# Moving the gated-activation and residual reloads of the FFN down-projection from the sync queue to the scalar queue, in smaller pieces, and reordering the vector engine's last combines and tail weight splits

A Trainium2 kernel in raw Bass, reviewed for correctness before it was run.

## The reference

~~~python
import math
import jax, jax.numpy as jnp
from jax import lax
import numpy as np
D_MODEL = 2048
BATCH = 1
SEQ = 512
DEPTH = 1
DEC_BATCH = 8
DEC_SEQ = 8
PAST_LEN = 4096
PAGE_SIZE = 128
MIX_WIDTH = D_MODEL
GLA_WIDTH = MIX_WIDTH // 2
SSD_WIDTH = MIX_WIDTH - GLA_WIDTH
GLA_HEADS = 4
GLA_HEAD_V = GLA_WIDTH // GLA_HEADS
GLA_HEAD_K = GLA_HEAD_V // 2
GLA_KDIM = GLA_HEADS * GLA_HEAD_K
GLA_LOWRANK = 16
GLA_GATE_NORMALIZER = 16.0
SSD_HEADDIM = 64
SSD_HEADS = SSD_WIDTH // SSD_HEADDIM
SSD_STATE = 128
SSD_GROUPS = 2
SSD_HPG = SSD_HEADS // SSD_GROUPS
SSD_CONV = 4
SSD_CONV_CH = SSD_WIDTH + 2 * SSD_GROUPS * SSD_STATE
FFN_DIM = 5632
FFN_CONV = 3
CHUNK = 64
EPS = 1e-6
IN_SIZES = (GLA_KDIM, GLA_KDIM, GLA_WIDTH, GLA_WIDTH, GLA_LOWRANK,
            SSD_WIDTH, SSD_CONV_CH, SSD_HEADS)
IN_COLS = sum(IN_SIZES)
kernel_name = "hymba_gla_ssd_convffn_step"
def _rmsnorm(x, w):
    xf = x.astype(jnp.float32)
    y = xf * lax.rsqrt(jnp.mean(xf * xf, axis=-1, keepdims=True) + EPS)
    return (y * w.astype(jnp.float32)).astype(x.dtype)
def _causal_dwconv(x, buf, w, b):
    width = w.shape[0]
    L = x.shape[1]
    xp = jnp.concatenate([buf.astype(x.dtype), x], axis=1)
    out = b + sum(xp[:, j:j + L] * w[j] for j in range(width))
    return out, xp[:, xp.shape[1] - (width - 1):]
def _to_chunks(a, c):
    B, L = a.shape[:2]
    return jnp.moveaxis(a.reshape((B, L // c, c) + a.shape[2:]), 1, 0)
def _from_chunks(a):
    n, B, c = a.shape[:3]
    return jnp.moveaxis(a, 0, 1).reshape((B, n * c) + a.shape[3:])
def _gla_chunked(q, k, v, lg, s0):
    L = q.shape[1]
    c = math.gcd(L, CHUNK)
    causal = jnp.tril(jnp.ones((c, c), dtype=bool))[None, :, :, None, None]
    def step(S, inp):
        qc, kc, vc, gc = inp
        b = jnp.cumsum(gc, axis=1)
        o_inter = jnp.einsum('bthk,bhkv->bthv', qc * jnp.exp(b), S)
        diff = b[:, :, None] - b[:, None, :]
        dec = jnp.exp(jnp.where(causal, diff, -jnp.inf))
        att = jnp.einsum('bthk,btshk,bshk->bhts', qc, dec, kc)
        o_intra = jnp.einsum('bhts,bshv->bthv', att, vc)
        b_last = b[:, -1]
        k_dec = kc * jnp.exp(b_last[:, None] - b)
        S_new = jnp.exp(b_last)[..., None] * S + jnp.einsum('bshk,bshv->bhkv', k_dec, vc)
        return S_new, o_inter + o_intra
    S, o = lax.scan(step, s0, tuple(_to_chunks(a, c) for a in (q, k, v, lg)))
    return _from_chunks(o), S
def _ssd_chunked(x, dt, la, Bm, Cm, h0):
    L = x.shape[1]
    c = math.gcd(L, CHUNK)
    causal = jnp.tril(jnp.ones((c, c), dtype=bool))[None, :, :, None, None]
    def step(h, inp):
        xc, dtc, lac, bc, cc = inp
        cum = jnp.cumsum(lac, axis=1)
        y_inter = jnp.einsum('btgn,bghpn->btghp', cc, h) * jnp.exp(cum)[..., None]
        diff = cum[:, :, None] - cum[:, None, :]
        dec = jnp.exp(jnp.where(causal, diff, -jnp.inf))
        cb = jnp.einsum('btgn,bsgn->btsg', cc, bc)
        y_intra = jnp.einsum('btsg,btsgh,bsgh,bsghp->btghp', cb, dec, dtc, xc)
        last = cum[:, -1]
        wdec = jnp.exp(last[:, None] - cum) * dtc
        h_new = jnp.exp(last)[..., None, None] * h + jnp.einsum('bsgh,bsgn,bsghp->bghpn', wdec, bc, xc)
        return h_new, y_inter + y_intra
    h, y = lax.scan(step, h0, tuple(_to_chunks(a, c) for a in (x, dt, la, Bm, Cm)))
    return _from_chunks(y), h
def _mixer(xn, s_gla, s_ssd, s_conv, p):
    B, L, _ = xn.shape
    f32 = jnp.float32
    proj = xn @ p['w_in']
    split_pts = np.cumsum(IN_SIZES)[:-1].tolist()
    q, k, v, g, lr, z, xbc, dtr = jnp.split(proj, split_pts, axis=-1)
    q = q.reshape(B, L, GLA_HEADS, GLA_HEAD_K).astype(f32) * (GLA_HEAD_K ** -0.5)
    k = k.reshape(B, L, GLA_HEADS, GLA_HEAD_K).astype(f32)
    v = v.reshape(B, L, GLA_HEADS, GLA_HEAD_V).astype(f32)
    lg = jax.nn.log_sigmoid((lr @ p['gla_w_gate2'] + p['gla_b_gate']).astype(f32)) / GLA_GATE_NORMALIZER
    lg = lg.reshape(B, L, GLA_HEADS, GLA_HEAD_K)
    o, S = _gla_chunked(q, k, v, lg, s_gla.astype(f32))
    o = _rmsnorm(o, p['gla_norm']) * jax.nn.silu(g.reshape(B, L, GLA_HEADS, GLA_HEAD_V).astype(f32))
    o_gla = o.reshape(B, L, GLA_WIDTH)
    xbc, conv_new = _causal_dwconv(xbc, s_conv, p['ssd_conv_w'], p['ssd_conv_b'])
    xbc = jax.nn.silu(xbc)
    xs, Bm, Cm = jnp.split(xbc, [SSD_WIDTH, SSD_WIDTH + SSD_GROUPS * SSD_STATE], axis=-1)
    xs = xs.reshape(B, L, SSD_GROUPS, SSD_HPG, SSD_HEADDIM).astype(f32)
    Bm = Bm.reshape(B, L, SSD_GROUPS, SSD_STATE).astype(f32)
    Cm = Cm.reshape(B, L, SSD_GROUPS, SSD_STATE).astype(f32)
    dt = jax.nn.softplus(dtr.astype(f32) + p['ssd_dt_bias'].astype(f32)).reshape(B, L, SSD_GROUPS, SSD_HPG)
    A = -jnp.exp(p['ssd_A_log'].astype(f32)).reshape(SSD_GROUPS, SSD_HPG)
    h0 = s_ssd.astype(f32).reshape(B, SSD_GROUPS, SSD_HPG, SSD_HEADDIM, SSD_STATE)
    y, h = _ssd_chunked(xs, dt, dt * A, Bm, Cm, h0)
    y = y + p['ssd_D'].astype(f32).reshape(SSD_GROUPS, SSD_HPG)[..., None] * xs
    y = y.reshape(B, L, SSD_GROUPS, SSD_WIDTH // SSD_GROUPS) * jax.nn.silu(
        z.reshape(B, L, SSD_GROUPS, SSD_WIDTH // SSD_GROUPS).astype(f32))
    y = _rmsnorm(y, p['ssd_norm'].reshape(SSD_GROUPS, SSD_WIDTH // SSD_GROUPS)).reshape(B, L, SSD_WIDTH)
    mix = jnp.concatenate([o_gla, y], axis=-1).astype(xn.dtype) @ p['w_out']
    h = h.reshape(B, SSD_HEADS, SSD_HEADDIM, SSD_STATE)
    return mix, S.astype(xn.dtype), h.astype(xn.dtype), conv_new.astype(xn.dtype)
def _conv_ffn(xn, s_ffn, p):
    u = xn @ p['ffn_w_in']
    u, buf = _causal_dwconv(u, s_ffn, p['ffn_conv_w'], p['ffn_conv_b'])
    a, b = jnp.split(u, 2, axis=-1)
    return (jax.nn.silu(a) * b) @ p['ffn_w_out'], buf.astype(xn.dtype)
def _layer(x, s_gla, s_ssd, s_conv, s_ffn, p):
    xn = _rmsnorm(x, p['n_mix_pre'])
    mix, g_new, h_new, c_new = _mixer(xn, s_gla, s_ssd, s_conv, p)
    x = x + _rmsnorm(mix, p['n_mix_post'])
    xn = _rmsnorm(x, p['n_ffn_pre'])
    f, f_new = _conv_ffn(xn, s_ffn, p)
    x = x + _rmsnorm(f, p['n_ffn_post'])
    return x, g_new, h_new, c_new, f_new
def setup_inputs(seed: int = 0) -> dict:
    key = jax.random.key(seed)
    ks = jax.random.split(key, 26)
    nrm = jax.random.normal
    f32 = jnp.float32
    dt = jnp.exp(jax.random.uniform(ks[16], (DEPTH, SSD_HEADS), f32,
                                    minval=math.log(1e-3), maxval=math.log(1e-1)))
    return {
        'x_prompt': nrm(ks[0], (BATCH, SEQ, D_MODEL), f32),
        'x_sample': nrm(ks[1], (DEC_BATCH, DEC_SEQ, D_MODEL), f32),
        'state_gla': 0.5 * nrm(ks[2], (DEPTH, DEC_BATCH, GLA_HEADS, GLA_HEAD_K, GLA_HEAD_V), f32),
        'state_ssd': 0.5 * nrm(ks[3], (DEPTH, DEC_BATCH, SSD_HEADS, SSD_HEADDIM, SSD_STATE), f32),
        'state_ssd_conv': nrm(ks[4], (DEPTH, DEC_BATCH, SSD_CONV - 1, SSD_CONV_CH), f32),
        'state_ffn_conv': nrm(ks[5], (DEPTH, DEC_BATCH, FFN_CONV - 1, 2 * FFN_DIM), f32),
        'norm_mix_pre': 1.0 + 0.02 * nrm(ks[6], (DEPTH, D_MODEL), f32),
        'norm_mix_post': 1.0 + 0.02 * nrm(ks[7], (DEPTH, D_MODEL), f32),
        'norm_ffn_pre': 1.0 + 0.02 * nrm(ks[8], (DEPTH, D_MODEL), f32),
        'norm_ffn_post': 1.0 + 0.02 * nrm(ks[9], (DEPTH, D_MODEL), f32),
        'w_in': nrm(ks[10], (DEPTH, D_MODEL, IN_COLS), f32) * D_MODEL ** -0.5,
        'gla_w_gate2': nrm(ks[11], (DEPTH, GLA_LOWRANK, GLA_KDIM), f32) * GLA_LOWRANK ** -0.5,
        'gla_b_gate': 0.1 * nrm(ks[12], (DEPTH, GLA_KDIM), f32),
        'gla_norm': 1.0 + 0.02 * nrm(ks[13], (DEPTH, GLA_HEAD_V), f32),
        'ssd_conv_w': nrm(ks[14], (DEPTH, SSD_CONV, SSD_CONV_CH), f32) * SSD_CONV ** -0.5,
        'ssd_conv_b': 0.01 * nrm(ks[15], (DEPTH, SSD_CONV_CH), f32),
        'ssd_dt_bias': dt + jnp.log(-jnp.expm1(-dt)),
        'ssd_A_log': jnp.log(jax.random.uniform(ks[17], (DEPTH, SSD_HEADS), f32, minval=1.0, maxval=16.0)),
        'ssd_D': 1.0 + 0.1 * nrm(ks[18], (DEPTH, SSD_HEADS), f32),
        'ssd_norm': 1.0 + 0.02 * nrm(ks[19], (DEPTH, SSD_WIDTH), f32),
        'w_out': nrm(ks[20], (DEPTH, MIX_WIDTH, D_MODEL), f32) * MIX_WIDTH ** -0.5,
        'ffn_w_in': nrm(ks[21], (DEPTH, D_MODEL, 2 * FFN_DIM), f32) * D_MODEL ** -0.5,
        'ffn_conv_w': nrm(ks[22], (DEPTH, FFN_CONV, 2 * FFN_DIM), f32) * FFN_CONV ** -0.5,
        'ffn_conv_b': 0.01 * nrm(ks[23], (DEPTH, 2 * FFN_DIM), f32),
        'ffn_w_out': nrm(ks[24], (DEPTH, FFN_DIM, D_MODEL), f32) * FFN_DIM ** -0.5,
    }
def reference(x_prompt, x_sample, state_gla, state_ssd, state_ssd_conv, state_ffn_conv,
              norm_mix_pre, norm_mix_post, norm_ffn_pre, norm_ffn_post, w_in,
              gla_w_gate2, gla_b_gate, gla_norm, ssd_conv_w, ssd_conv_b, ssd_dt_bias,
              ssd_A_log, ssd_D, ssd_norm, w_out, ffn_w_in, ffn_conv_w, ffn_conv_b, ffn_w_out):
    dt_ = x_prompt.dtype
    xp, xs = x_prompt, x_sample
    gp, hp, cp, fp = [], [], [], []
    gs, hs, cs, fs = [], [], [], []
    for l in range(DEPTH):
        p = dict(n_mix_pre=norm_mix_pre[l], n_mix_post=norm_mix_post[l],
                 n_ffn_pre=norm_ffn_pre[l], n_ffn_post=norm_ffn_post[l], w_in=w_in[l],
                 gla_w_gate2=gla_w_gate2[l], gla_b_gate=gla_b_gate[l], gla_norm=gla_norm[l],
                 ssd_conv_w=ssd_conv_w[l], ssd_conv_b=ssd_conv_b[l], ssd_dt_bias=ssd_dt_bias[l],
                 ssd_A_log=ssd_A_log[l], ssd_D=ssd_D[l], ssd_norm=ssd_norm[l], w_out=w_out[l],
                 ffn_w_in=ffn_w_in[l], ffn_conv_w=ffn_conv_w[l], ffn_conv_b=ffn_conv_b[l],
                 ffn_w_out=ffn_w_out[l])
        B = xp.shape[0]
        xp, g1, h1, c1, f1 = _layer(
            xp,
            jnp.zeros((B, GLA_HEADS, GLA_HEAD_K, GLA_HEAD_V), dt_),
            jnp.zeros((B, SSD_HEADS, SSD_HEADDIM, SSD_STATE), dt_),
            jnp.zeros((B, SSD_CONV - 1, SSD_CONV_CH), dt_),
            jnp.zeros((B, FFN_CONV - 1, 2 * FFN_DIM), dt_),
            p)
        xs, g2, h2, c2, f2 = _layer(xs, state_gla[l], state_ssd[l], state_ssd_conv[l],
                                    state_ffn_conv[l], p)
        gp.append(g1); hp.append(h1); cp.append(c1); fp.append(f1)
        gs.append(g2); hs.append(h2); cs.append(c2); fs.append(f2)
    return (xp, xs,
            jnp.stack(gp), jnp.stack(hp), jnp.stack(cp), jnp.stack(fp),
            jnp.stack(gs), jnp.stack(hs), jnp.stack(cs), jnp.stack(fs))
_drawn_inputs = setup_inputs
def setup_inputs(seed=0):
    import zlib
    import numpy as np
    out = dict(_drawn_inputs(seed))
    spreads = {}
    factors = {'norm_mix_post': 3.426,
     'norm_ffn_pre': 2.787,
     'norm_ffn_post': 4.818,
     'gla_norm': 6.457,
     'ssd_conv_b': 3.058,
     'ssd_norm': 3.988,
     'ffn_conv_b': 6.87}
    for name, (base, spread) in spreads.items():
        noise = np.random.default_rng([zlib.crc32(name.encode()), seed]).standard_normal(out[name].shape)
        drawn = base * np.exp(spread * noise) if base else spread * noise
        out[name] = __import__('jax').numpy.asarray(drawn.astype(out[name].dtype))
    for name, factor in factors.items():
        out[name] = (out[name] * factor).astype(out[name].dtype)
    return out
~~~

## The kernel before

This version passed the check below.

Parts that the change does not touch are left out, as marked.

~~~python
from contextlib import ExitStack
import numpy as np
import concourse.bass as bass
from concourse import mybir
F32 = mybir.dt.float32
F32R = mybir.dt.float32r
U8 = mybir.dt.uint8
ALU = mybir.AluOpType
ACT = mybir.ActivationFunctionType
P = 128
D = 2048
SEQ, BATCHES, DEC = 512, 8, 8
SMP = BATCHES * DEC
T = SEQ + SMP
KT = D // P
GH, GK, GV = 4, 128, 256
RANK = 16
SH, SD, SN, SG = 16, 64, 128, 2
SC = 4
F = 5632
FT = F // P
FC = 3
EPS = 1e-6
GATE_NORM = 16.0
CH = 128
NC = SEQ // CH
HALF = T // 2
LEVELS = [CH >> (i + 1) for i in range(7)]
PAIR_TILES, PAIR_UNITS = 2, 4
IN_PAIRS = 22
OUT_PAIRS = KT // 2
# ... lines 32 to 34 left out
BLOCKS = FT // 2
RING = 4
KP = KT // 2
UP_UNITS = KP // 2
STD = 4
W_UNIT0 = FFN_UNIT0 + STD * UP_UNITS
WUNITS = (FT - STD) * UP_UNITS
DOWN_UNIT0 = W_UNIT0 + WUNITS
DOWN_KP, DOWN_PAIRS = FT // 2 - 1, KT // 2
WINDOWS = ((2, 3, 4, 3, 5, 4), (2, 3, 5, 3, 4, 4), (2, 3, 4, 5, 4, 3), (2, 4, 4, 5, 3, 3), (3, 4, 4, 4, 3, 3),
           (3, 3, 5, 4, 3, 3), (4, 4, 3, 5, 3, 2), (4, 4, 4, 4, 5))
PASSES = [(r, j, sum(WINDOWS[j][:r]), sum(WINDOWS[j][:r + 1])) for r in range(6) for j in range(DOWN_PAIRS)
          if r < len(WINDOWS[j])]
STEPS = [(p, kp) for p, (r, j, first, stop) in enumerate(PASSES) for kp in range(first, stop)]
FIRST_STEP = [sum(q < p for q, kp in STEPS) for p in range(len(PASSES))]
END_STEP = [sum(q <= p for q, kp in STEPS) - 1 for p in range(len(PASSES))]
LAST_USE = [max(i for i, (p, kp) in enumerate(STEPS) if kp == k) for k in range(DOWN_KP)]
DOWN_UNITS = len(STEPS) // 2
ALL_UNITS = WUNITS + DOWN_UNITS
TAIL_UNIT0 = DOWN_UNIT0 + DOWN_UNITS
TAIL_UNITS = 4
UNITS = TAIL_UNIT0 + TAIL_UNITS
G_SLOTS = 5
LAST_PASS = [max(p for p, (r, i, first, stop) in enumerate(PASSES) if i == j) for j in range(DOWN_PAIRS)]
LAST_TILES = (14, 15) + tuple(range(14))
BY_VE = (len(PASSES) - 2, len(PASSES) - 1)
STAGED = [p for p, (r, j, first, stop) in enumerate(PASSES) if r and p not in BY_VE]
# ... lines 62 to 64 left out
PRODUCTS = ((A11, B11), (A12, B21), (S2, T2), (S3, T3), (S1, T1), (S4, B22), (A22, T4))
DOWN_PRODUCTS = ((A11, G11), (A12, G21), (S2, G2), (S3, G3), (S1, G1), (S4, G22), (A22, G4))
M_AT = (0, 2, 3, 1, 5, 6, 4)
M_SPLIT = 4
LAST_STD = (0, 1, 2, 3, 4, 5, 6, 7, 12, 13, 14, 15, 8, 9, 10, 11)
STD_FREES = (1, 5, 10, 12)
LAST_UNITS = (1, 2, 0, 3)
XBC_TILES = 12
N_TILE0 = 1 + XBC_TILES
BESIDE = 32
Z_N, Q_N, K_N, G_N, V_N, G2_N = 0, 8, 12, 16, 18, 26
GAP_TR, GAP_STEP, GAP_SMP, GAP_YNORM = 0, 5, 21, 31
GAP_GATE, GAP_ATT, GAP_V, GAP_KD, GAP_CHUNK, GAP_GSMP = 32, 37, 38, 53, 56, 60
LATE_B = 2 * BESIDE - 1 - GAP_GSMP
COL = {}
# ... lines 80 to 86 left out
NVEC = _n
MASK_TRI, MASK_TRI_S = 8, 9
VE_ADDS = ((7, 11, 15), (3, 7, 11, 14, 15))
POOL_SUMS, VE_SUMS = (1, 3, 4, 6, 7, 9, 10, 12), (5, 8, 11, 13, 14)
PADW = SC - 1 + SEQ + BATCHES * (SC - 1 + DEC)
CONVW = PADW - (SC - 1)
FPADW = FC - 1 + SEQ + BATCHES * (FC - 1 + DEC)
FCONVW = FPADW - (FC - 1)
SAMPLE_STEPS = (0, 5, 6, 7)
def att_base(s):
    return GH * s + sum(t < s for t in SAMPLE_STEPS)
def build(nc, xT, weights, vecs, ident_d, masks_d, gate2, sconv_in, fconv_in, fvec_d, gla_in,
          ssdT_in, ssd_in, yT, gla_p, ssd_p, sconv_out, fconv_out, gla_s, ssd_s):
    y_spill = nc.dram_tensor("y_spill", [2, 8, P, T], F32, kind="Internal").ap()
    spill = nc.dram_tensor("spill", [BESIDE, P, T], F32, kind="Internal").ap()
    h_spill = nc.dram_tensor("h_spill", [KT, P, T], F32, kind="Internal").ap()
    g_spill = nc.dram_tensor("g_spill", [FT, P, T], F32, kind="Internal").ap()
    with ExitStack() as ctx:
        def sb(name, shape, dt=F32):
            return ctx.enter_context(nc.sbuf_tensor(name, shape, dt))
        def sem(name):
            return ctx.enter_context(nc.semaphore(name))
# ... lines 109 to 116 left out
        with nc.sbuf_tensor("x_flat", [P, 2 * KT, T], F32) as x_flat:
            pass
        with nc.sbuf_tensor("ops_a", [P, 2 * KT * T], F32R) as ops_a:
# ... lines 120 to 126 left out
        with nc.sbuf_tensor("smalls", [P, 2448], F32) as smalls:
            pass
        with nc.sbuf_tensor("ops_c", [P, 2448], F32R) as ops_c:
# ... lines 130 to 133 left out
        with nc.sbuf_tensor("misc", [P, T], F32) as misc:
# ... lines 135 to 139 left out
        with nc.sbuf_tensor("arena", [P, 16768], F32) as arena:
            pass
        with nc.sbuf_tensor("ops_b", [P, 16768], F32R) as ops_b:
# ... lines 143 to 148 left out
        with nc.sbuf_tensor("tail", [P, 4736], F32) as tail:
            pass
        with nc.sbuf_tensor("w_third", [P, 4736], F32R) as w_third:
# ... lines 152 to 154 left out
        psum_proj = ctx.enter_context(nc.psum_tensor("psum_proj", [P, 4, 512], F32))
        work = ctx.enter_context(nc.psum_tensor("psum_work", [P, 4, 512], F32))
# ... lines 157 to 163 left out
        GQ, GKK, GB, GE = A(0, 2304), A(2304, 2304), A(4608, 2304), A(6912, 2304)
# ... lines 165 to 173 left out
        S = TL(3712, 1024).rearrange("p (h v) -> p h v", h=GH)
# ... lines 175 to 183 left out
        XC = A(0, 6912).rearrange("p (n t) -> p n t", n=12)
# ... lines 185 to 187 left out
        W = A(13312, 2048).rearrange("p (h t) -> p h t", h=SH)
# ... lines 189 to 217 left out
        XF = x_flat[:].rearrange("p n t -> p (n t)")
# ... lines 219 to 268 left out
        def g_low_part(kp):
            at = 4032 * (kp % G_SLOTS) + 2016
            return ops_c[:, 0:2016] if kp % G_SLOTS == 4 else ops_a[:, at:at + 2016]
        def g_sums(kp):
            at = 4032 * (kp % G_SLOTS) + 2016
            return m_stage[:] if kp == 0 else smalls[:, 0:2016] if kp % G_SLOTS == 4 else XF[:, at:at + 2016]
# ... lines 275 to 279 left out
        H_FIRST = 10
# ... lines 281 to 329 left out
        sconv_st = sem("sconv_st")
        block_in = [sem("block_in%d" % i) for i in range(4)]
        squared, h_squared, msum_mm, mroot = (sem(n) for n in ("squared", "h_squared", "msum_mm", "mroot"))
        h_st, ffn_in, st_hi = (sem(n) for n in ("h_st", "ffn_in", "st_hi"))
# ... lines 334 to 336 left out
        ws_ready, whs_ready, wl_ready = (sem(n) for n in ("ws_ready", "whs_ready", "wl_ready"))
        part_out, g_st = sem("part_out"), sem("g_st")
        h_back, y_st = sem("h_back"), sem("y_st")
        block_in.append(sem("block_in4"))
        m_acc = [sem("m_acc0"), sem("m_acc1")]
        block = ctx.enter_context(nc.Block())
# ... lines 343 to 356 left out
        def product_done(p, q):
            if q == 6 and END_STEP[p] % 2:
                return units_done, DOWN_UNIT0 + END_STEP[p] // 2 + 1
            return tile_mm, DOWN_MM0 + sum(6 + (END_STEP[i] % 2 == 0) for i in range(p)) + q + 1
        def product_out(p, q):
            if p in BY_VE:
                return taken, DOWN_TAKEN0 + 7 * BY_VE.index(p) + q + 1
            return part_out, FT - STD + 7 * p + q + 1
        def accumulated(p):
            return [16 * (STAGED.index(i) + 1) for i in STAGED if i <= p and PASSES[i][1] == PASSES[p][1]][-1]
        HALF_TILES = 4
# ... lines 368 to 372 left out
        UP_TAKEN0 = STD_TAKEN0 + 2 * STD
        DOWN_TAKEN0 = UP_TAKEN0 + 6 * (FT - STD)
        LAST_TAKEN0 = DOWN_TAKEN0 + 7 * len(BY_VE)
        FREE_MM0 = HALF_TILES
        UP_MM0 = FREE_MM0 + len(STD_FREES)
        DOWN_MM0 = UP_MM0 + 6 * (FT - STD)
        LAST_MM0 = DOWN_MM0 + sum(6 + (s % 2 == 0) for s in END_STEP)
        def kp_landed(slot, times):
            return block_in[slot], (48, 48, 48, 96, 0)[slot] + 16 * times
        def up_taken(g):
            return UP_TAKEN0 + 6 * (g - STD)
        def up_mm(g):
            return UP_MM0 + 6 * (g - STD)
        X_OPS0, G_OPS0 = 2 * KT, 2 * KT + KP
        def freed(kp):
            if kp == 0:
                return WUNITS - 14
            if kp < 4:
                return WUNITS - 4 + kp // 2
            if kp == 4:
                return WUNITS + 2
            return WUNITS + LAST_USE[kp - G_SLOTS] // 2
        made = [WUNITS - 8, WUNITS - 2, WUNITS + 3, WUNITS + 6, WUNITS + 9]
        for _kp in range(5, DOWN_KP):
            made.append(max(freed(_kp) + 2, made[-1] + 3))
        g_made_at = {w: kp for kp, w in enumerate(made)}
        g_high_at = {(w if kp else WUNITS - 4): kp for kp, w in enumerate(made)}
        g_low_at = {WUNITS - 3: ((0, 0),), WUNITS - 2: ((0, 1),), WUNITS - 1: ((1, 0), (1, 1))}
        g_low_at[made[2] + 1] = ((2, 0), (2, 1))
        for _kp in range(3, DOWN_KP):
            for _half in range(2):
                g_low_at[made[_kp] + 1 + _half] = ((_kp, _half),)
        TAIL_FREED, H_FREED = (WUNITS + LAST_USE[kp] // 2 for kp in (16, 17))
        combined_at = {WUNITS + END_STEP[p] // 2 + 3: j for j, p in enumerate(LAST_PASS) if p not in BY_VE}
        L = BATCHES - LATE_B
        def cut(ap, n):
            return ap[:, n * HALF:(n + 1) * HALF]
        def last_bank(e):
            return pair_of_banks((0, 1, 3)[e // 2 % 3])[:, e % 2, 0:HALF]
        def half_bank(e):
            return psum_proj[:, (2, 3, 0, 1)[e % 4], 0:HALF]
        TOK_TILES = ((0, P), (P, P), (2 * P, HALF - 2 * P))
        @block.sync
        def _(sp):
            sp.dma_start(xin[0], xT[0]).then_inc(x_in[0], 16)
            sp.dma_start(raw[:, 0], weights[0]).then_inc(raw_in[0], 16)
            sp.dma_start(xin[1], xT[1]).then_inc(x_in[1], 16)
            sp.dma_start(raw[:, 1], weights[1]).then_inc(raw_in[1], 16)
            for c in (2, 3):
                sp.dma_start(xin[c], xT[c]).then_inc(x_in[2], 16)
            def weights_in(start, stop):
                with sp.Fori(start, stop) as i:
                    for j in range(2):
                        sp.wait_ge(lo_ready, 2 * i + j - 1)
                        sp.dma_start(raw[:, j], weights[bass.ds(2 * i + j, 1)].rearrange("o p a b -> (o p) a b"))\
                            .then_inc(raw_in[j], 16)
            weights_in(1, (OUT_UNIT0 + 2) // 2)
            sp.wait_ge(y_kept, 32)
            for g in range(SG):
                sp.wait_ge(ylo_kept[g], 16)
            for i in range(4):
                a, z = 2 * i, 2 * i + 2
                sp.wait_ge(*((x_read, i + 1) if i < 3 else (units_done, OUT_UNIT0 - 2)))
                sp.dma_start(x_hi[:, a:z, :].bitcast(F32), y_spill[0, a:z].rearrange("n p t -> p n t"))\
                    .then_inc(block_in[i], 16)
                sp.dma_start(x_lo[:, a:z, :].bitcast(F32), y_spill[1, a:z].rearrange("n p t -> p n t"))\
                    .then_inc(block_in[i], 16)
            weights_in((OUT_UNIT0 + 2) // 2, (W_UNIT0 + 2) // 2)
            def kp_load(kp):
                if kp == 4:
                    sp.wait_ge(taken, DOWN_TAKEN0)
                    sp.wait_ge(fo_st, 16)
                    sp.wait_ge(g_st, 16 * FT)
                else:
                    sp.wait_ge(units_done, W_UNIT0 + freed(kp) + 1)
                    sp.wait_ge(g_st, 16 * (2 * kp + 2))
                sp.dma_start(g_sums(kp)[:, 0:1152].rearrange("p (n t) -> p n t", n=2),
                             g_spill[2 * kp:2 * kp + 2].rearrange("n p t -> p n t")).then_inc(block_in[kp % G_SLOTS], 16)
            def h_load(first, stop):
                sp.dma_start(h_in[:, first:stop], h_spill[first:stop].rearrange("n p t -> p n t")).then_inc(h_back, 16)
            for w in range(2, ALL_UNITS + 2):
                unit = W_UNIT0 + w
                sp.wait_ge(lo_ready, unit - 1)
                sp.wait_ge(ws_ready, w - 1)
                sp.dma_start(raw[:, unit % 2], weights[unit]).then_inc(raw_in[unit % 2], 16)
                for kp in range(DOWN_KP):
                    if freed(kp) + 3 == w:
                        kp_load(kp)
                if w == TAIL_FREED + 3:
                    sp.wait_ge(units_done, W_UNIT0 + TAIL_FREED + 1)
                    sp.dma_start(g_tails_in, g_spill[2 * DOWN_KP:FT].rearrange("n p t -> p n t")).then_inc(block_in[1], 16)
                if w == H_FREED + 3:
                    sp.wait_ge(units_done, W_UNIT0 + H_FREED + 1)
                    h_load(0, H_FIRST)
            weights_in((TAIL_UNIT0 + 2) // 2, UNITS // 2)
            sp.wait_ge(units_done, DOWN_UNIT0 + LAST_USE[18] // 2 + 1)
            h_load(H_FIRST, KT)
        @block.gpsimd
        def _(pool):
            def weight_lo(unit, slot, r):
                pool.wait_ge(hi_ready, unit + 1)
                nc.gpsimd.tensor_tensor(w_lo[:, slot], raw[:, r], w_hi[:, slot].bitcast(F32),
                                        ALU.subtract).then_inc(lo_ready, 1)
            weight_lo(0, 0, 0)
            weight_lo(1, 1, 1)
            def weights_lo(start, stop):
                with pool.Fori(start, stop) as i:
                    for j in range(4):
                        weight_lo(4 * i + 2 + j, (2 + j) % 4, j % 2)
# ... lines 482 to 485 left out
            for j in range(4):
                pool.wait_ge(yhi, j + 1)
                nc.gpsimd.tensor_tensor(XC[:, j], XC[:, j], yh[:, j], ALU.subtract).then_inc(ylo, 1)
            for j in range(2):
# ... lines 490 to 493 left out
            def add_x(n, kt):
                pool.wait_ge(h_m, KT * n + kt + 1)
                pool.wait_ge(block_in[kt // 4], 96 if kt >= 12 else 48)
                h = cut(h_of(kt), n)
                nc.gpsimd.tensor_tensor(h, h, cut(xres(kt), n), ALU.add).then_inc(added_p, 1)
# ... lines 499 to 514 left out
            for p in STAGED:
                j = PASSES[p][1]
                for half, (first, stop) in enumerate(((0, M_SPLIT), (M_SPLIT, 7))):
                    pool.wait_ge(*product_out(p, stop - 1))
                    pool.dma_start(m_of(j, first, stop), m_stage[:, first * HALF:stop * HALF], accum_op=ALU.add)\
                        .then_inc(m_acc[half], 16)
            def square_sum(n, kt):
                pool.wait_ge(squared, Y_SQUARES0 + KT * n + kt + 1)
                done = POOL_SUMS.index(kt)
                if n or done:
                    pool.wait_ge(ysq_sum, len(POOL_SUMS) * n + done)
                nc.gpsimd.tensor_tensor(cut(fsum, n), cut(fsum if done else fsq[0], n), cut(fsq[kt % 4], n),
                                        ALU.add).then_inc(ysq_sum, 1)
            def add_h(n, kt):
                pool.wait_ge(y_m, KT * n + kt + 1)
                a = cut(acc(LAST_TILES[kt]), n)
                nc.gpsimd.tensor_tensor(a, a, cut(h_in[:, LAST_TILES[kt] ^ 1], n), ALU.add).then_inc(added_p, 1)
            for kt in POOL_SUMS:
                square_sum(0, kt)
            pool.wait_ge(h_back, 32)
            adds = [kt for kt in range(KT) if kt not in VE_ADDS[0]]
            for kt, first, stop in ((1, 0, 0), (3, 0, 0), (4, 0, 1), (6, 1, 1), (7, 1, 2), (9, 2, 2), (10, 2, 3),
                                    (12, 3, len(adds))):
                square_sum(1, kt)
                for j in range(first, stop):
                    add_h(0, adds[j])
            for kt in range(KT):
                if kt not in VE_ADDS[1]:
                    add_h(1, kt)
        @block.scalar
        def _(act):
            def weight_hi(unit, half_unit, slot, r, wait=True):
# ... lines 547 to 562 left out
            for kt in range(KT):
                x = xin[kt // 4][:, kt % 4 * T:(kt % 4 + 1) * T]
                act.wait_ge(x_in[min(kt // 4, 2)], 32 if kt >= 8 else 16)
                nc.scalar.activation(x_hi[:, kt], x, ACT.Copy, scale=V("mix_pre", kt)).then_inc(x_hi_w, 1)
                if kt >= 4:
# ... lines 568 to 850 left out
            for c in range(3):
                act.dma_start(A(9216 + 2304 * c, 2304), xT[c]).then_inc(block_in[c], 16)
            for j, to in enumerate((A(9216 + 3 * 2304, T), rows_13, rows_14, rows_15)):
                if j == 3:
                    act.wait_ge(gla_p_out, 16)
                    act.wait_ge(sconv_st, 16)
                act.dma_start(to, xT[3, :, T * j:T * (j + 1)]).then_inc(block_in[3], 16)
            for c in range(2):
                d0 = 8 * c + KT
# ... lines 860 to 871 left out
            def hi_a(w):
# ... lines 873 to 876 left out
                else:
                    act.wait_ge(units_done, unit - 2 if w >= 3 else W_UNIT0 - 2 if w == 1 else W_UNIT0)
                nc.scalar.activation(w_slot(w, 0)[:, 0:6], raw[:, w % 2, 2:8], ACT.Copy).then_inc(hi_ready, 1)
            def hi_s(w):
# ... lines 881 to 894 left out
            def h_high(n, kt):
# ... lines 896 to 901 left out
                if n and kt % 2:
                    act.dma_start(h_spill[kt - 1:kt + 1].rearrange("n p t -> p n t"),
                                  h_pair(kt // 2).rearrange("p (n t) -> p n t", n=2)).then_inc(h_st, 16)
            for e in range(HALF_TILES):
# ... lines 906 to 947 left out
            def states_in(c):
                act.wait_ge(ffn_in, 32 if c < 21 else 48)
                if c:
                    act.wait_ge(g_st, 16 * c)
                nc.scalar.activation(smp[:, :, :, 0:FC - 1],
                                     fstate[:, 32 * c:32 * c + 32].rearrange("p (j b t) -> p j b t", j=2, b=BATCHES),
# ... lines 954 to 965 left out
                nc.scalar.activation(samples(o[:, :, FC - 1:]), smp[:, :, :, DEC:], ACT.Copy).then_inc(f_padout, 1)
            def silu(c):
                act.wait_ge(f_padout, c + 1)
                act.wait_ge(f_taps, 2 * c + 1)
                nc.scalar.activation(gbuf[:, 0:SEQ], ftap[0][:, 0:SEQ], ACT.Silu)
                nc.scalar.activation(
                    gbuf[:, SEQ:T].rearrange("p (b t) -> p b t", b=BATCHES),
                    ftap[0][:, SEQ + FC - 1:].rearrange("p (b t) -> p b t", b=BATCHES)[:, :, 0:DEC], ACT.Silu)\
                    .then_inc(f_silu, 1)
            def g_out(c):
                act.wait_ge(f_prod, c + 1)
                act.dma_start(g_spill[c], gbuf).then_inc(g_st, 16)
            def g_highs(kp):
                act.wait_ge(op_sum, KP + kp + 1)
                if kp == 0:
                    act.wait_ge(units_done, DOWN_UNIT0 - 3)
                nc.scalar.activation(g_high_part(kp), g_sums(kp), ACT.Copy).then_inc(op_high, 1)
            def g_tail_highs():
                act.wait_ge(*kp_landed(1, 5))
                for q in range(2):
                    nc.scalar.activation(g_tail(2 * DOWN_KP + q, 0), g_tails_in[:, q], ACT.Copy).then_inc(op_high, 1)
            def take_pass(p):
                r, j, first, stop = PASSES[p]
                for q in range(7):
                    act.wait_ge(*product_done(p, q))
# ... lines 991 to 1052 left out
            new_states(3)
            hi_a(4)
            hi_s(4)
            silu(3)
            g_out(3)
            for w in range(3, ALL_UNITS):
                g, u = STD + w // UP_UNITS, w % UP_UNITS
                more = w + 2 < ALL_UNITS
                conv = STD < g <= FT
                step = 2 * (w - WUNITS)
                if more:
                    hi_a(w + 2)
                if conv and u == 0:
                    states_in(g - 1)
                    tap_zero(g - 1, 0)
                    tap_zero(g - 1, 1)
                if u == 3 and w < WUNITS:
                    p1_copy(g)
                if step in END_STEP and END_STEP.index(step) not in BY_VE:
                    take_pass(END_STEP.index(step))
                if more:
                    hi_s(w + 2)
                if conv and u == 0:
                    new_states(g - 1)
                if conv and u == 1:
                    silu(g - 1)
                if w == WUNITS + 1:
                    act.wait_ge(f_padout, FT)
                    act.dma_start(fconv_out.rearrange("p b c -> p (b c)"), fout).then_inc(fo_st, 16)
                if conv and u == 2:
                    g_out(g - 1)
                if step + 1 in END_STEP and END_STEP.index(step + 1) not in BY_VE:
                    take_pass(END_STEP.index(step + 1))
                if w in g_high_at:
                    g_highs(g_high_at[w])
                if w == TAIL_FREED + 3:
                    g_tail_highs()
                if w >= ALL_UNITS - 2:
                    hi_tail(w - ALL_UNITS + 2)
            hi_tail(2)
            hi_tail(3)
            def root_of_tokens(n):
                act.wait_ge(ysq_mm, 2 * n + 1)
                nc.scalar.activation(rstd[:, 8 * n:8 * n + 2], work[:, n, 448:450], ACT.Sqrt, bias=V("eps"), scale=1.0 / D)
                w = TOK_TILES[2][1]
                nc.scalar.activation(rstd[0:w, 8 * n + 2:8 * n + 3], work[0:w, n, 450:451], ACT.Sqrt,
                                     bias=V("eps", rows=w), scale=1.0 / D).then_inc(mroot, 1)
            for n in range(2):
                for kt in range(KT):
                    act.wait_ge(taken, LAST_TAKEN0 + KT * n + kt + 1)
                    if kt - 4 in POOL_SUMS or kt == 4:
                        act.wait_ge(ysq_sum, len(POOL_SUMS) * n + POOL_SUMS.index(max(kt - 4, 1)) + 1)
                    elif kt > 4:
                        act.wait_ge(ysq_vsum, len(VE_SUMS) * n + VE_SUMS.index(max(kt - 4, 5)) + 1)
                    nc.scalar.activation(cut(fsq[kt % 4], n), cut(acc(LAST_TILES[kt]), n), ACT.Square).then_inc(squared, 1)
                    if n and kt == 2:
                        act.wait_ge(fo_st, 16)
                        root_of_tokens(0)
            root_of_tokens(1)
# ... lines 1112 to 1120 left out
            act.wait_ge(y_st, 16 * KT)
            act.wait_ge(fo_st, 16)
            act.wait_ge(sconv_st, 16)
            act.wait_ge(ssd_p_out, 16)
# ... lines 1125 to 1129 left out
        def _(pe):
# ... lines 1131 to 1158 left out
            def sum_tokens(sources, bank, done, start=True, stop=True):
                for n in range(2):
                    for i, s in enumerate(sources):
                        mm = nc.tensor.matmul(work[:, bank + n, 0:HALF], ones[:], s[:, n * HALF:(n + 1) * HALF],
                                              start=start and i == 0, stop=stop and i == len(sources) - 1)
# ... lines 1164 to 1247 left out
            COL_GROUPS = (0, 32, 64, 96)
# ... lines 1249 to 1461 left out
            def half_tile(tile, unit, slot, ring, ops, first=False, between=None):
                pe.wait_ge(taken, tile + 1)
                pe.wait_ge(lo_ready, unit + 1)
                for k in range(8):
                    if first and k % 2 == 0:
                        pe.wait_ge(block_in[k // 2], 32)
                    mm = products(slot, k, ring, HALF, k == 0, k == 7, *ops(k))
                    if k == 7:
# ... lines 1470 to 1573 left out
            def up_unit(g, u):
                w = UP_UNITS * (g - STD) + u
                hi, lo = w_slot(w, 0), w_slot(w, 1)
                pe.wait_ge(lo_ready, W_UNIT0 + w + 1)
                pe.wait_ge(wl_ready, w + 1)
                for kk in range(2):
# ... lines 1580 to 1601 left out
            def down_step(s):
# ... lines 1603 to 1606 left out
                if kk == 0:
                    pe.wait_ge(lo_ready, W_UNIT0 + w + 1)
                    pe.wait_ge(wl_ready, w + 1)
                pe.wait_ge(op_low, G_OPS0 + kp + 1)
                for q, (wp, go) in enumerate(DOWN_PRODUCTS):
                    if first:
                        if q == 0:
                            pe.wait_ge(*(product_out(p - 2, 6) if p >= 2 else (taken, up_taken(FT - 1) + 6 * p)))
                        elif p >= 1:
                            pe.wait_ge(*product_out(p - 1, q - 1))
                        else:
                            pe.wait_ge(*((part_out, FT - STD) if q == 1 else (taken, up_taken(FT - 1) + q - 1)))
                    mm = three(bank(7 * p + q), hi[:, 2 * wp + kk], lo[:, 2 * wp + kk], cut(g_high_part(kp), go),
                               cut(g_low_part(kp), go), first, last)
# ... lines 1621 to 1629 left out
            def last_down():
                pe.wait_ge(op_low, G_OPS0 + DOWN_KP + 2)
                for e in range(2 * KT):
                    n, d = e // KT, e % KT
# ... lines 1634 to 1677 left out
        def _(ve):
# ... lines 1679 to 2113 left out
            def sums_first(w):
                s, r = sum_views(w)
                ve.wait_ge(raw_in[w % 2], 16 * ((W_UNIT0 + w) // 2) + 16)
                if w >= 2:
                    ve.wait_ge(wl_ready, w - 1)
# ... lines 2119 to 2133 left out
            def direct_lows(w):
                ve.wait_ge(hi_ready, W_UNIT0 + w + 1)
                if w == 0:
                    ve.wait_ge(lo_ready, W_UNIT0)
                tt_op(w_slot(w, 1)[:, 0:6], raw[:, w % 2, 2:8], w_slot(w, 0)[:, 0:6].bitcast(F32), ALU.subtract)\
                    .then_inc(lo_ready, 1)
# ... lines 2140 to 2230 left out
            def form(j):
                if 2 <= j < 5:
                    ve.wait_ge(tile_mm, FREE_MM0 + j)
                if j == 5:
                    ve.wait_ge(units_done, W_UNIT0)
                if j in (1, 6, 7):
                    ve.wait_ge(op_low, X_OPS0 + j)
# ... lines 2238 to 2260 left out
            def take_std(g, j):
                pd, banks = fpad[j], pair_of_banks(((1, 0), (3, 2))[g % 2][j])
                ve.wait_ge(units_done, FFN_UNIT0 + UP_UNITS * (g + 1))
                if g:
                    ve.wait_ge(g_st, 16 * g)
                    ve.wait_ge(f_padout, g)
                tt_op(pd[:, FC - 1:FC - 1 + SEQ].rearrange("p (n t) -> p n t", n=2), banks[:, :, 0:256],
# ... lines 2268 to 2270 left out
            def evacuate(g):
                at, split, n = FC - 1, FC - 1 + HALF, 7 * (g - STD)
                ve.wait_ge(tile_mm, up_mm(g) + 2)
                ve.wait_ge(part_out, g - STD + 1)
                ve.wait_ge(g_st, 16 * g)
                ve.wait_ge(f_padout, g)
                tt_op(fpad[0][:, at:split], bank(n + 1), part0, ALU.add).then_inc(taken, 1)
# ... lines 2278 to 2291 left out
                to_samples(0, bank(n + 5), part0, ALU.add).then_inc(taken, 1)
                ve.wait_ge(units_done, W_UNIT0 + UP_UNITS * (g - STD + 1))
                tt_op(fpad[1][:, at:split], bank(n + 6), part1, ALU.add).then_inc(taken, 1)
            def tap_one(c, j):
# ... lines 2296 to 2314 left out
            def g_first(kp):
                f = g_sums(kp).rearrange("p (n t) -> p n t", n=7)
                ve.wait_ge(*kp_landed(kp % G_SLOTS, kp // G_SLOTS + 1))
                own(tt_op(f[:, G3:G1 + 1], f[:, G4:G4 + 1].broadcast_to([P, 2, HALF]), f[:, G22:G11 + 1], ALU.subtract))
                return steps[0]
# ... lines 2320 to 2335 left out
            def g_tail_lows():
                for q in range(2):
                    ve.wait_ge(op_high, G_OPS0 + DOWN_KP + q + 1)
                    k = 2 * DOWN_KP + q
                    tt_op(g_tail(k, 1), g_tails_in[:, q], g_tail(k, 0).bitcast(F32), ALU.subtract).then_inc(op_low, 1)
            def take_pass(p):
                j = PASSES[p][1]
                for half in range(2):
                    ve.wait_ge(m_acc[half], accumulated(p))
                for q in range(7):
                    ve.wait_ge(*product_done(p, q))
                    m = m_of(j, M_AT[q], M_AT[q] + 1)
                    tt_op(m, bank(7 * p + q), m, ALU.add).then_inc(taken, 1)
            def combine(j):
                p = LAST_PASS[j]
                m = m_of(j).rearrange("p (n t) -> p n t", n=7)
# ... lines 2352 to 2363 left out
                own(tt_op(m[:, 4:6], m[:, 4:6], m[:, 0:1].broadcast_to([P, 2, HALF]), ALU.add))
            def tail_lows(v):
                ve.wait_ge(hi_ready, TAIL_UNIT0 + v + 1)
                tt_op(w_lo[:, (2 + v) % 4], raw[:, v % 2], w_hi[:, (2 + v) % 4].bitcast(F32), ALU.subtract)\
# ... lines 2368 to 2434 left out
            for w in range(3, ALL_UNITS):
                g, u = STD + w // UP_UNITS, w % UP_UNITS
                conv, kp = STD < g <= FT, g_made_at.get(w)
                step = 2 * (w - WUNITS)
                if w + 1 < ALL_UNITS:
                    direct_lows(w + 1)
                if w + 2 < ALL_UNITS:
                    first_step = sums_first(w + 2)
                if step in END_STEP and END_STEP.index(step) in BY_VE:
                    take_pass(END_STEP.index(step))
                if w + 1 < ALL_UNITS:
                    sum_lows(w + 1)
                for low_kp, half in g_low_at.get(w, ()):
                    g_lows(low_kp, half)
                if kp is not None:
                    g_first_step = g_first(kp)
                if w + 2 < ALL_UNITS:
                    second_step = sums_second(w + 2, first_step)
                if kp is not None:
                    g_second_step = g_second(kp, g_first_step)
                if conv and u < 2:
                    tap_one(g - 1, u)
                if w + 2 < ALL_UNITS:
                    sums_third(w + 2, second_step)
                if kp is not None:
                    g_third(kp, g_second_step)
                if conv and u < 2:
                    tap_two(g - 1, u)
                if conv and u == 2:
                    gate_product(g - 1)
                if u == 3 and w < WUNITS:
                    evacuate(g)
                if step + 1 in END_STEP[:-1] and END_STEP.index(step + 1) in BY_VE:
                    take_pass(END_STEP.index(step + 1))
                if w in combined_at:
                    combine(combined_at[w])
                if w == TAIL_FREED + 3:
                    g_tail_lows()
                if w >= ALL_UNITS - 2:
                    tail_lows(w - ALL_UNITS + 2)
            take_pass(BY_VE[1])
            def take_last(e):
                ve.wait_ge(tile_mm, LAST_MM0 + e + 1)
                a = cut(acc(LAST_TILES[e % KT]), e // KT)
                tt_op(a, last_bank(e), a, ALU.add).then_inc(taken, 1)
            def y_of(n, kt):
                if kt == 0:
                    ve.wait_ge(ysq_mm, 2 * n + 2)
                    ve.wait_ge(h_back, 32)
                    ve.wait_ge(squared, Y_SQUARES0 + KT * (n + 1))
                a, d = cut(acc(LAST_TILES[kt]), n), LAST_TILES[kt]
                stt(a, a, V("ffn_post", d), work[:, n, 0:HALF], ALU.mult, ALU.mult).then_inc(y_m, 1)
                if kt in VE_ADDS[n]:
                    ve.wait_ge(y_m, KT * n + kt + 1)
                    tt_op(a, a, cut(h_in[:, d ^ 1], n), ALU.add).then_inc(added_v, 1)
            def square_sum(n, kt):
                ve.wait_ge(squared, Y_SQUARES0 + KT * n + kt + 1)
                done = VE_SUMS.index(kt)
                if n or done:
                    ve.wait_ge(ysq_vsum, len(VE_SUMS) * n + done)
                tt_op(cut(fsum_v, n), cut(fsum_v if done else fsq[2], n), cut(fsq[kt % 4], n),
                      ALU.add).then_inc(ysq_vsum, 1)
            settle()
            for e in range(2 * KT):
                take_last(e)
                if e in (1, 6):
                    tail_lows(2 + e // 5)
                if e in (3, 5, 8):
                    combine((4, 5, 6)[e // 3 - (e == 3)])
                    settle()
                n, kt = divmod(e - 1, KT)
                if kt in VE_SUMS:
                    square_sum(n, kt)
                if e == KT + 3:
                    reciprocals(4, (0,))
                if KT + 5 <= e:
                    y_of(0, e - KT - 5)
            for kt in range(KT - 5, KT):
                y_of(0, kt)
                if kt == KT - 2:
                    reciprocals(5, (1,))
# ... lines 2516 to 2519 left out
def _weights(w_in, w_out, f_in, f_out):
# ... lines 2521 to 2523 left out
    def by_tile(w):
        return w.reshape(2, 8, P, -1, P).transpose(3, 0, 2, 1, 4).reshape(-1, P, 8, P)
    std = f_in.reshape(2, 8, P, 2, FT, P)[:, :, :, :, :STD].transpose(4, 0, 3, 2, 1, 5).reshape(-1, P, 8, P)
    up = f_in.reshape(UP_UNITS, 2, 2, P, 2, FT, P)
    up = np.stack([up[:, :, o, :, ab] for o, ab in ((0, 1), (0, 0), (1, 0), (1, 1))])
    up = up.transpose(4, 1, 3, 0, 2, 5)[STD:]
    up = np.concatenate([up[:-1], up[-1:, LAST_UNITS]]).reshape(-1, P, 8, P)
    down = f_out.reshape(FT, P, KT, P).transpose(2, 0, 1, 3)
    blocks = [[down[2 * PASSES[p][1] + n, 2 * kp + 1 - o] for o, n in ((0, 1), (0, 0), (1, 0), (1, 1))] for p, kp in STEPS]
    blocks = np.array(blocks).reshape(DOWN_UNITS, 2, 4, P, P).transpose(0, 3, 2, 1, 4).reshape(-1, P, 8, P)
    tail = down[list(LAST_TILES), 2 * DOWN_KP:].reshape(-1, 8, P, P).transpose(0, 2, 1, 3)
    out = w_out.reshape(2, 8, P, KT, P).transpose(0, 3, 2, 1, 4)[::-1]
    out = np.concatenate([out[:, 8:], out[:, :8]], axis=1).reshape(-1, P, 8, P)
# ... lines 2537 to 2549 left out
def kernel(**inputs):
# ... lines 2551 to 2589 left out
    for name, v in arrays:
        v = np.ascontiguousarray(v)
        fed[f"in_{name}_dram"] = v
        args.append(nc.dram_tensor(f"in_{name}_dram", v.shape, mybir.dt.from_np(v.dtype), kind="ExternalInput").ap())
    for name, shape in outs:
        args.append(nc.dram_tensor(f"out_{name}_dram", shape, F32, kind="ExternalOutput").ap())
# ... lines 2596 to 2611 left out
~~~

## The change

The change takes the `kp_load`, tail and `h_load` transfers off the sync engine, so that in the down-projection its queue only streams weight units. The scalar engine issues them as soon as their slot is free. The first ten residual tiles are loaded in small pieces spread over several units, three of them right after the tail slot frees. On the vector engine, the combines of output pairs 5 and 4 move into the last unit, and the tail weight low parts are made earlier, so that less work remains between the last products and the final sums.

~~~diff
--- before.py
+++ after.py
@@ -402,9 +402,11 @@
         for _kp in range(3, DOWN_KP):
             for _half in range(2):
                 g_low_at[made[_kp] + 1 + _half] = ((_kp, _half),)
         TAIL_FREED, H_FREED = (WUNITS + LAST_USE[kp] // 2 for kp in (16, 17))
-        combined_at = {WUNITS + END_STEP[p] // 2 + 3: j for j, p in enumerate(LAST_PASS) if p not in BY_VE}
+        combined_at = {min(WUNITS + END_STEP[p] // 2 + 3, ALL_UNITS - 1): (j,) for j, p in enumerate(LAST_PASS)
+                       if p not in BY_VE}
+        combined_at[ALL_UNITS - 1] = (5, 4)
         L = BATCHES - LATE_B
         def cut(ap, n):
             return ap[:, n * HALF:(n + 1) * HALF]
         def last_bank(e):
@@ -437,37 +439,14 @@
                     .then_inc(block_in[i], 16)
                 sp.dma_start(x_lo[:, a:z, :].bitcast(F32), y_spill[1, a:z].rearrange("n p t -> p n t"))\
                     .then_inc(block_in[i], 16)
             weights_in((OUT_UNIT0 + 2) // 2, (W_UNIT0 + 2) // 2)
-            def kp_load(kp):
-                if kp == 4:
-                    sp.wait_ge(taken, DOWN_TAKEN0)
-                    sp.wait_ge(fo_st, 16)
-                    sp.wait_ge(g_st, 16 * FT)
-                else:
-                    sp.wait_ge(units_done, W_UNIT0 + freed(kp) + 1)
-                    sp.wait_ge(g_st, 16 * (2 * kp + 2))
-                sp.dma_start(g_sums(kp)[:, 0:1152].rearrange("p (n t) -> p n t", n=2),
-                             g_spill[2 * kp:2 * kp + 2].rearrange("n p t -> p n t")).then_inc(block_in[kp % G_SLOTS], 16)
-            def h_load(first, stop):
-                sp.dma_start(h_in[:, first:stop], h_spill[first:stop].rearrange("n p t -> p n t")).then_inc(h_back, 16)
             for w in range(2, ALL_UNITS + 2):
                 unit = W_UNIT0 + w
                 sp.wait_ge(lo_ready, unit - 1)
                 sp.wait_ge(ws_ready, w - 1)
                 sp.dma_start(raw[:, unit % 2], weights[unit]).then_inc(raw_in[unit % 2], 16)
-                for kp in range(DOWN_KP):
-                    if freed(kp) + 3 == w:
-                        kp_load(kp)
-                if w == TAIL_FREED + 3:
-                    sp.wait_ge(units_done, W_UNIT0 + TAIL_FREED + 1)
-                    sp.dma_start(g_tails_in, g_spill[2 * DOWN_KP:FT].rearrange("n p t -> p n t")).then_inc(block_in[1], 16)
-                if w == H_FREED + 3:
-                    sp.wait_ge(units_done, W_UNIT0 + H_FREED + 1)
-                    h_load(0, H_FIRST)
             weights_in((TAIL_UNIT0 + 2) // 2, UNITS // 2)
-            sp.wait_ge(units_done, DOWN_UNIT0 + LAST_USE[18] // 2 + 1)
-            h_load(H_FIRST, KT)
         @block.gpsimd
         def _(pool):
             def weight_lo(unit, slot, r):
                 pool.wait_ge(hi_ready, unit + 1)
@@ -530,9 +509,9 @@
                 a = cut(acc(LAST_TILES[kt]), n)
                 nc.gpsimd.tensor_tensor(a, a, cut(h_in[:, LAST_TILES[kt] ^ 1], n), ALU.add).then_inc(added_p, 1)
             for kt in POOL_SUMS:
                 square_sum(0, kt)
-            pool.wait_ge(h_back, 32)
+            pool.wait_ge(h_back, 160)
             adds = [kt for kt in range(KT) if kt not in VE_ADDS[0]]
             for kt, first, stop in ((1, 0, 0), (3, 0, 0), (4, 0, 1), (6, 1, 1), (7, 1, 2), (9, 2, 2), (10, 2, 3),
                                     (12, 3, len(adds))):
                 square_sum(1, kt)
@@ -974,8 +953,20 @@
                     .then_inc(f_silu, 1)
             def g_out(c):
                 act.wait_ge(f_prod, c + 1)
                 act.dma_start(g_spill[c], gbuf).then_inc(g_st, 16)
+            def kp_load(kp):
+                if kp == 4:
+                    act.wait_ge(taken, DOWN_TAKEN0)
+                    act.wait_ge(fo_st, 16)
+                    act.wait_ge(g_st, 16 * FT)
+                else:
+                    act.wait_ge(units_done, W_UNIT0 + freed(kp) + 1)
+                    act.wait_ge(g_st, 16 * (2 * kp + 2))
+                act.dma_start(g_sums(kp)[:, 0:1152].rearrange("p (n t) -> p n t", n=2),
+                              g_spill[2 * kp:2 * kp + 2].rearrange("n p t -> p n t")).then_inc(block_in[kp % G_SLOTS], 16)
+            def h_load(first, stop):
+                act.dma_start(h_in[:, first:stop], h_spill[first:stop].rearrange("n p t -> p n t")).then_inc(h_back, 16)
             def g_highs(kp):
                 act.wait_ge(op_sum, KP + kp + 1)
                 if kp == 0:
                     act.wait_ge(units_done, DOWN_UNIT0 - 3)
@@ -1061,8 +1052,21 @@
                 conv = STD < g <= FT
                 step = 2 * (w - WUNITS)
                 if more:
                     hi_a(w + 2)
+                for kp in range(DOWN_KP):
+                    if kp != 4 and freed(kp) + 1 == w:
+                        kp_load(kp)
+                if w == TAIL_FREED + 1:
+                    act.wait_ge(units_done, W_UNIT0 + TAIL_FREED + 1)
+                    act.dma_start(g_tails_in, g_spill[2 * DOWN_KP:FT].rearrange("n p t -> p n t")).then_inc(block_in[1], 16)
+                if w == TAIL_FREED + 2:
+                    h_load(0, 1)
+                if w == TAIL_FREED + 3:
+                    h_load(1, 3)
+                if w > H_FREED and w - H_FREED - 1 < 7:
+                    act.wait_ge(units_done, W_UNIT0 + H_FREED + 1)
+                    h_load(w - H_FREED + 2, w - H_FREED + 3)
                 if conv and u == 0:
                     states_in(g - 1)
                     tap_zero(g - 1, 0)
                     tap_zero(g - 1, 1)
@@ -1071,8 +1075,10 @@
                 if step in END_STEP and END_STEP.index(step) not in BY_VE:
                     take_pass(END_STEP.index(step))
                 if more:
                     hi_s(w + 2)
+                if w == WUNITS + 4:
+                    kp_load(4)
                 if conv and u == 0:
                     new_states(g - 1)
                 if conv and u == 1:
                     silu(g - 1)
@@ -1090,8 +1096,10 @@
                 if w >= ALL_UNITS - 2:
                     hi_tail(w - ALL_UNITS + 2)
             hi_tail(2)
             hi_tail(3)
+            act.wait_ge(units_done, DOWN_UNIT0 + LAST_USE[18] // 2 + 1)
+            h_load(H_FIRST, KT)
             def root_of_tokens(n):
                 act.wait_ge(ysq_mm, 2 * n + 1)
                 nc.scalar.activation(rstd[:, 8 * n:8 * n + 2], work[:, n, 448:450], ACT.Sqrt, bias=V("eps"), scale=1.0 / D)
                 w = TOK_TILES[2][1]
@@ -2465,23 +2473,26 @@
                 if u == 3 and w < WUNITS:
                     evacuate(g)
                 if step + 1 in END_STEP[:-1] and END_STEP.index(step + 1) in BY_VE:
                     take_pass(END_STEP.index(step + 1))
-                if w in combined_at:
-                    combine(combined_at[w])
+                if w >= ALL_UNITS - 2:
+                    tail_lows(w - ALL_UNITS + 2)
+                for j in combined_at.get(w, ()):
+                    if w >= ALL_UNITS - 1:
+                        settle()
+                    combine(j)
                 if w == TAIL_FREED + 3:
                     g_tail_lows()
-                if w >= ALL_UNITS - 2:
-                    tail_lows(w - ALL_UNITS + 2)
             take_pass(BY_VE[1])
+            tail_lows(2)
             def take_last(e):
                 ve.wait_ge(tile_mm, LAST_MM0 + e + 1)
                 a = cut(acc(LAST_TILES[e % KT]), e // KT)
                 tt_op(a, last_bank(e), a, ALU.add).then_inc(taken, 1)
             def y_of(n, kt):
                 if kt == 0:
                     ve.wait_ge(ysq_mm, 2 * n + 2)
-                    ve.wait_ge(h_back, 32)
+                    ve.wait_ge(h_back, 160)
                     ve.wait_ge(squared, Y_SQUARES0 + KT * (n + 1))
                 a, d = cut(acc(LAST_TILES[kt]), n), LAST_TILES[kt]
                 stt(a, a, V("ffn_post", d), work[:, n, 0:HALF], ALU.mult, ALU.mult).then_inc(y_m, 1)
                 if kt in VE_ADDS[n]:
@@ -2496,12 +2507,12 @@
                       ALU.add).then_inc(ysq_vsum, 1)
             settle()
             for e in range(2 * KT):
                 take_last(e)
-                if e in (1, 6):
-                    tail_lows(2 + e // 5)
-                if e in (3, 5, 8):
-                    combine((4, 5, 6)[e // 3 - (e == 3)])
+                if e == 3:
+                    tail_lows(3)
+                if e == 6:
+                    combine(6)
                     settle()
                 n, kt = divmod(e - 1, KT)
                 if kt in VE_SUMS:
                     square_sum(n, kt)
~~~

## The check

The check is the build for the chip, then a run in the instruction-level simulator with its race detector on. The run must end, and the outputs must be finite and agree with the reference within bounds. The ways it can end:

A. it passes
B. a data race: two accesses to the same memory (SBUF, PSUM or DRAM) that nothing orders, a PSUM bank conflict among them
C. a semaphore race: a wait that different increments can meet, or an increment or clear that is not ordered with a wait and can change what the wait sees
D. deadlock or hang: instructions wait on each other for ever, whether the build finds the cycle, the simulator stops, or the run times out
E. NaN or inf turns up in an output or on the way
F. wrong values: finite, but they differ from the reference by more than the check allows
G. a read of memory that was never written or still holds another tile's data, or an access out of bounds
H. the build refuses the kernel: no space, an operand or instruction that the hardware rules do not allow, or a check of the builder such as low-precision accumulation
I. the chip stops the program with an error

## The review, before the run

**Constants.** `WUNITS` is 160, `ALL_UNITS` is 244 and there are 47 passes. `END_STEP[40..46]` is 149, 153, 156, 159, 162, 165, 167. `LAST_USE[16..18]` is 141, 150, 163, so `TAIL_FREED` is 230 and `H_FREED` is 235.

**`kp_load` on ACT.** It runs at `w == freed(kp) + 1`, after `hi_a(w + 2)`. That call already waits for `units_done >= unit - 2`, which is `W_UNIT0 + freed + 1`, so the explicit wait adds no stall. `hi_a(freed + 3)` reads `raw`, so it must follow that unit's `raw_in`. SP issues that unit only after the `lo_ready` and `ws_ready` waits it had at the old load point. ACT therefore knows at least what SP knew.
- The last load is kp 20 at w 228, inside the loop.
- VE needs kp at `made[kp] >= freed + 2`. ACT issues it one trip earlier and needs nothing VE makes after trip `freed`. No cycle.
- kp 4 loads at w 164. `fout` leaves at 161, `g_out(43)` is at 162, and VE's last `evacuate` is at 159. All three waits can be met, and VE first wants it at 169.

**`block_in` counts.** Slot 1 gets kp 1, 6, 11, 16 and then the tail, matching `kp_landed(1, 5)`. Each load follows the last use of the previous occupant, so two loads are never in flight on one count.

**`h_back`.** The pieces are 0, 1–2, then 3 to 9 one at a time for w 236 to 242, then 10–15. That is ten DMAs, or 160. Both visible waits, in Pool and `y_of`, were raised to 160, the full total. The last load precedes ACT's squares, so Pool cannot wait on something queued behind it.

**Space for the early `h_in` tiles.** Previously tiles 0–9 waited for unit 235. Now tiles 0–2 start after unit 230.
- Slot 1 is columns 4032–8064 and slot 3 starts at 12096. `H_FIRST = 10` puts `h_in` at 12096 − 5760 = 6336.
- Tiles 0–2 then fill 6336–8064, the end of slot 1. Tiles 3–9 fill slot 2 exactly.
- The 2304 columns left in slot 1 hold the two tail tiles' high and low parts, provided the low parts overwrite `g_tails_in`, as `g_low_part` does over `g_sums` in slots 1–3.
- If `g_tails_in` had its own place under tiles 0–2, the loads at w 232 and 233 would clobber it before `g_tail_highs`. The definitions are hidden, but the piece boundaries at 3 and 10 match the in-place layout exactly.

**Combines.** The dictionary gives 235:7, 237:0, 239:1, 241:2, 242:3, 243:(5, 4), and pair 6 stays at e = 6. Each pair is combined once, before its tiles are taken (pair 4 at e = 10, pair 5 at 12, pair 6 at 14).
- Pair 4 needs the accumulate DMA of pass 44. ACT takes that pass at w 241 and Pool issues it without needing VE's trip 243.
- Pair 5 needs VE's own `take_pass(45)` at w 242, which signals `taken`, not the `own` count. `combine` computes `p = LAST_PASS[j]`, presumably for this wait, in hidden lines. If it relied on later `tile_mm` waits, the earlier call would be ordered only by the `settle()` before it, through the steps of pair 3. This is the place that deserves the least trust.
- The `settle()` before the final loop covers the last steps of 5 and 4.

**Tail weights.** `tail_lows` still runs 0, 1, 2, 3, so `lo_ready` counts are unchanged. `tail_lows(2)` follows `take_pass(46)`, which waits for the last unit, so its slot is no longer read. It needs `hi_tail(2)`, whose raw data need only `tail_lows(0)`. `tail_lows(3)` at e = 3 needs raw freed by `tail_lows(1)`. PE uses unit 3 only from its thirteenth tile. No cycle.

**DRAM.** The kp loads keep their `g_st` waits, and the tail load follows kp 4's wait for all of them. `h_spill` was written long before w 232 and its ordering reaches ACT through `raw_in`.

**Numerics.** The arithmetic and the order of sums into each tile are unchanged.

Chances: A 0.79, B 0.10, C 0.02, D 0.04, E 0.01, F 0.02, G 0.01, H 0.01, I 0.00.

Forecast: A

## The result

The version passed the check. It also gave the right result on a Trainium2 chip.

## Which parts matter

Each of these was run through the same check:

- the change without its part at lines 441 to 469 (from `def kp_load(kp):`) of the kernel before: failed with a data race ("RaceCondition: Single-core race (core 0) / WRITE(m_stage) without proper synchronization with prior op WRITE(m_stage) that updates block_in0 to 64, but this WRITE only waited on block_in0 >= 48. Both are SDMA packets (numbered per (queue, engine) ring, over the whole run, in the order their producers registered them): prior is packets on HWDGE queue of SP (qSPDynamicHW) engines 0,1,2,3,4,5,6,7,8,9,10,11,12,13,14,15 (#300 on engine 0); current is packets on HWDGE queue of Activation (qActDynamicHW) engines 0,1,2,3,4,5,6,7,8,9,10,11,12,13,14,15 (#142 on en")
- the change without its part at lines 1065 to 1075 (from `if conv and u == 0:`) of the kernel before: deadlocked ("DeadlockException: Deadlock detected! / simulate(): machine quiescent with 16 timeline(s) still parked — deadlock: /   core 0 I-1047: parked on SemWait { wait: SyncWait { sync_type: semaphore, id: 249, ant_name: Some("part_out"), wait_mode: sem_ge_imm, wait_value: Some(100), wait_reg: None }, receive_overhead_ns: 8 }")

## Why

**The move has two halves, and both are needed.** The loads leave the sync block and appear in the scalar engine's unit loop, the last residual load right after it.

With the sync loads left in place, kp 0 was loaded twice. `g_sums(0)` is `m_stage`, and the run reported two unordered writes to it. The sync queue's DMA takes `block_in0` to 64, while the scalar queue's DMA had only waited for 48. Those are the numbers of `kp_landed(0, 1)`: base 48, plus 16.

With the scalar loads left out instead, nobody fetched the gate tiles:
- In scalar order, `kp_load(0)` stands at w = 147, `g_highs(0)` at 156 and the first staged `take_pass`, pass 8, at 172. The vector engine's `g_first(0)` stands at w = 152.
- The printed wait, `part_out` ≥ 100, equals 40 + 7·8 + 3 + 1. That is the value of Pool's wait for product 3 of pass 8, its first in `for p in STAGED`; the tensor engine has an equal wait only in pass 9, which it cannot reach here.
- Pool therefore waits for the scalar engine's pass 8, which needs products from the tensor engine. Those need weight low parts that the vector engine makes only after `g_first(0)`, which waits for `block_in[0]` ≥ 64, and the removed load was its only source.

The other parked timelines are not printed, so the middle of this chain is read from the code.

**Slot reuse.** Each kp load except kp 4 runs at `freed(kp) + 1 == w`, behind `act.wait_ge(units_done, W_UNIT0 + freed(kp) + 1)`. From kp 5 on, `freed` is the unit of the previous occupant's last use. Dropping that wait would leave only the equal one in `hi_a(w + 2)`; loading one trip sooner without it could overwrite operands still being read (not run).

**kp 4.** Its waits are `taken`, `fo_st` and `g_st` ≥ 16·44. The scalar engine itself issues the `fo_st` DMA at w = 161 and `g_out(43)` at w = 162. `if w == WUNITS + 4:` puts the load at 164, after both. Placed before its own `g_out(43)`, the engine would wait on an instruction behind it (not run). The vector engine wants kp 4 at w = 169.

**Residual tiles.** The pieces are 0, 1–2, seven single tiles at w = 236 to 242, and 10–15. That is ten DMAs, and both visible waits ask for 160. Waiting for the whole total matters. The Trainium skill's page "DMA: Bandwidth & Descriptors" says that when DMAs in flight share a semaphore, an intermediate value does not tell which bytes have landed. A wait kept at 32 could be met by two of the ten DMAs, and would say nothing of the other tiles (not run).

**Vector engine.** `combined_at` ends with pair 3 at 242 and `(5, 4)` at 243; pair 6 stays in the last loop but moves from e = 8 to e = 6. Each pair is combined once, and before its first tile is taken: positions 10, 12 and 14 of `LAST_TILES`. Pass 44 ends at step 162, so the scalar engine takes it at w = 241. The vector engine takes pass 45 itself at 242. The `tail_lows` order remains 0, 1, 2, 3, so the `lo_ready` counts keep their meaning.

**Not settled.** The full run reported no collision, but does not show whether a hidden line of `combine` orders pair 5 after `take_pass(45)`. It also does not show whether tiles 0–2 of `h_in` avoid `g_tails_in` by address or by order. No part run touched the vector reordering, the `h_back` thresholds or the early residual pieces alone.

## On a chip

The version also gave the right result on a Trainium2 chip, so correctness there rests on that reported run and not on the simulator alone. Whether the move saves time is not shown: the Trainium skill's "DMA: Bandwidth & Descriptors" says DMAs issued from different engines run on the same 16 DMA engines, and that spreading them saves only issue time.

## The review in hindsight

The forecast of A was right. The deciding step was: "ACT issues it one trip earlier and needs nothing VE makes after trip `freed`. No cycle." Together with the `units_done` wait it covers overwriting and deadlock for the loads from kp 5 on. The count "ten DMAs, or 160" closes the residual wait. The kp 4 paragraph placed each of its three waits by trip number.

One real gap: the review treated the loads as slot traffic and never named `m_stage`, the destination of kp 0, although `g_sums` says so and one part run raced there. Following that buffer closes the later side: kp 0 is loaded once at w = 147 and its last low half is made at w = 158. The first staged pass, which also uses `m_stage`, ends at w = 172 and needs the tensor engine to have consumed those operands.

The review's "pair 6 stays at e = 6" is also inexact: the kernel before combined pair 6 at e = 8. The move is harmless, since `take_pass(46)` stands before the loop and the first tile of pair 6 is taken at e = 14.

The doubt about `combine(5)` was stated as conditional. The pass removes it without showing the line that answers it.

## What to carry to other kernels

When DMA loads move from one engine's queue to another, check that every load exists exactly once. Left in both places, the loads wrote one buffer with nothing between them; left in neither, the consumers' semaphore never arrived and the machine stopped. When one DMA is split into several on one semaphore, count the pieces and raise every wait that needs them all to the new total, because intermediate values do not say which bytes have landed.
